# A change to a kernel

A Trainium2 kernel in Tile. Each change is traced through the code before it is run; then its result is given, and at the end why.

## The reference

~~~python
import math
import jax, jax.numpy as jnp
from jax import lax
import numpy as np
D_MODEL = 1024
BATCH = 1
SEQ = 1024
DEPTH = 1
ATTN_WIDTH = D_MODEL // 2
SSM_WIDTH = D_MODEL - ATTN_WIDTH
HEAD_DIM = 64
N_Q_HEADS = ATTN_WIDTH // HEAD_DIM
N_KV_HEADS = 2
Q_PER_KV = N_Q_HEADS // N_KV_HEADS
KV_WIDTH = N_KV_HEADS * HEAD_DIM
WINDOW = 128
BLOCK = 128
SSM_GROUP = 16
N_SSM_GROUPS = SSM_WIDTH // SSM_GROUP
STATE = 64
D_FF = 4 * D_MODEL
IN_WIDTH = ATTN_WIDTH + 2 * KV_WIDTH + SSM_WIDTH
N_MOD = 6
EPS = 1e-6
NEG_INF = -1e30
DT_MIN = 1e-3
DT_MAX = 1e-1
kernel_name = "hymba_swa_s5_sqrelu_adaln"
def rmsnorm(x, g):
    xf = x.astype(jnp.float32)
    y = xf * lax.rsqrt(jnp.mean(xf * xf, axis=-1, keepdims=True) + EPS)
    return (y * g.astype(jnp.float32)).astype(x.dtype)
def alibi_slopes():
    s = 2.0 ** (-8.0 * np.arange(1, N_Q_HEADS + 1) / N_Q_HEADS)
    return jnp.asarray(s, dtype=jnp.float32).reshape(N_KV_HEADS, Q_PER_KV)
def sliding_window_attention(q, k, v, sinks):
    b, l = q.shape[0], q.shape[1]
    nb = l // BLOCK
    qb = q.reshape(b, nb, BLOCK, N_KV_HEADS, Q_PER_KV, HEAD_DIM)
    def band(t):
        t = t.reshape(b, l, N_KV_HEADS, HEAD_DIM)
        tp = jnp.pad(t, ((0, 0), (BLOCK, 0), (0, 0), (0, 0)))
        tb = tp.reshape(b, nb + 1, BLOCK, N_KV_HEADS, HEAD_DIM)
        return jnp.concatenate([tb[:, :-1], tb[:, 1:]], axis=2)
    kb, vb = band(k), band(v)
    scores = jnp.einsum('bnqhgd,bnshd->bnhgqs', qb, kb).astype(jnp.float32) * (HEAD_DIM ** -0.5)
    r = jnp.arange(BLOCK)[:, None]
    j = jnp.arange(2 * BLOCK)[None, :]
    diff = BLOCK + r - j
    key_pos = (jnp.arange(nb)[:, None, None] - 1) * BLOCK + j[None]
    valid = ((diff >= 0) & (diff < WINDOW))[None] & (key_pos >= 0)
    bias = -alibi_slopes()[:, :, None, None] * diff.astype(jnp.float32)
    scores = jnp.where(valid[None, :, None, None], scores + bias, NEG_INF)
    sink = jnp.broadcast_to(sinks.astype(jnp.float32).reshape(1, 1, N_KV_HEADS, Q_PER_KV, 1, 1),
                            scores.shape[:-1] + (1,))
    probs = jax.nn.softmax(jnp.concatenate([scores, sink], axis=-1), axis=-1)[..., :-1]
    out = jnp.einsum('bnhgqs,bnshd->bnqhgd', probs.astype(v.dtype), vb)
    return out.reshape(b, l, ATTN_WIDTH)
def s5_mixer(u, lam_re, lam_im, log_dt, b_re, b_im, c_re, c_im, d_skip, w_glu, b_glu):
    bsz, l = u.shape[0], u.shape[1]
    uf = u.astype(jnp.float32)
    ug = uf.reshape(bsz, l, N_SSM_GROUPS, SSM_GROUP)
    dt = jnp.exp(log_dt.astype(jnp.float32))[:, None]
    lr = lam_re.astype(jnp.float32)
    li = lam_im.astype(jnp.float32)
    mag = jnp.exp(lr * dt)
    ang = li * dt
    ab_r = mag * jnp.cos(ang)
    ab_i = mag * jnp.sin(ang)
    nr = ab_r - 1.0
    ni = ab_i
    den = lr * lr + li * li
    f_r = (nr * lr + ni * li) / den
    f_i = (ni * lr - nr * li) / den
    br = b_re.astype(jnp.float32)
    bi = b_im.astype(jnp.float32)
    bb_r = f_r[..., None] * br - f_i[..., None] * bi
    bb_i = f_r[..., None] * bi + f_i[..., None] * br
    bu_r = jnp.einsum('blgc,gpc->blgp', ug, bb_r)
    bu_i = jnp.einsum('blgc,gpc->blgp', ug, bb_i)
    a_r = jnp.broadcast_to(ab_r, bu_r.shape)
    a_i = jnp.broadcast_to(ab_i, bu_i.shape)
    def combine(e1, e2):
        a1r, a1i, b1r, b1i = e1
        a2r, a2i, b2r, b2i = e2
        return (a2r * a1r - a2i * a1i,
                a2r * a1i + a2i * a1r,
                a2r * b1r - a2i * b1i + b2r,
                a2r * b1i + a2i * b1r + b2i)
    _, _, h_r, h_i = lax.associative_scan(combine, (a_r, a_i, bu_r, bu_i), axis=1)
    y = (jnp.einsum('blgp,gcp->blgc', h_r, c_re.astype(jnp.float32))
         - jnp.einsum('blgp,gcp->blgc', h_i, c_im.astype(jnp.float32)))
    y = y.reshape(bsz, l, SSM_WIDTH) + d_skip.astype(jnp.float32) * uf
    z = jax.nn.gelu(y).astype(u.dtype)
    return z * jax.nn.sigmoid(z @ w_glu + b_glu)
def setup_inputs(seed: int = 0) -> dict:
    key = jax.random.key(seed)
    ks = jax.random.split(key, 32)
    f32 = jnp.float32
    def nrm(k, shape, scale):
        return jax.random.normal(k, shape, f32) * scale
    def gain(k, shape):
        return 1.0 + 0.05 * jax.random.normal(k, shape, f32)
    L, G, P, C = DEPTH, N_SSM_GROUPS, STATE, SSM_GROUP
    n_idx = jnp.arange(P, dtype=f32)[None, None, :]
    return {
        "x": nrm(ks[0], (BATCH, SEQ, D_MODEL), 1.0),
        "c": nrm(ks[1], (BATCH, D_MODEL), 1.0),
        "w_ada": nrm(ks[2], (L, D_MODEL, N_MOD * D_MODEL), 0.5 * D_MODEL ** -0.5),
        "b_ada": nrm(ks[3], (L, N_MOD * D_MODEL), 0.02),
        "pre_mix_g": gain(ks[4], (L, D_MODEL)),
        "w_in": nrm(ks[5], (L, D_MODEL, IN_WIDTH), D_MODEL ** -0.5),
        "attn_sinks": nrm(ks[6], (L, N_Q_HEADS), 0.5),
        "lam_re": -0.5 * jnp.exp(0.05 * jax.random.normal(ks[7], (L, G, P), f32)),
        "lam_im": math.pi * n_idx + 0.01 * jax.random.normal(ks[8], (L, G, P), f32),
        "log_dt": jax.random.uniform(ks[9], (L, G), f32, math.log(DT_MIN), math.log(DT_MAX)),
        "b_re": nrm(ks[10], (L, G, P, C), (2.0 * C) ** -0.5),
        "b_im": nrm(ks[11], (L, G, P, C), (2.0 * C) ** -0.5),
        "c_re": nrm(ks[12], (L, G, C, P), (2.0 * P) ** -0.5 * 4.0),
        "c_im": nrm(ks[13], (L, G, C, P), (2.0 * P) ** -0.5 * 4.0),
        "d_skip": nrm(ks[14], (L, SSM_WIDTH), 1.0),
        "w_glu": nrm(ks[15], (L, SSM_WIDTH, SSM_WIDTH), SSM_WIDTH ** -0.5),
        "b_glu": nrm(ks[16], (L, SSM_WIDTH), 0.02),
        "attn_out_g": gain(ks[17], (L, ATTN_WIDTH)),
        "ssm_out_g": gain(ks[18], (L, SSM_WIDTH)),
        "w_out": nrm(ks[19], (L, D_MODEL, D_MODEL), D_MODEL ** -0.5),
        "post_mix_g": gain(ks[20], (L, D_MODEL)),
        "pre_mlp_g": gain(ks[21], (L, D_MODEL)),
        "w_mlp_in": nrm(ks[22], (L, D_MODEL, D_FF), D_MODEL ** -0.5),
        "w_mlp_out": nrm(ks[23], (L, D_FF, D_MODEL), D_FF ** -0.5),
        "post_mlp_g": gain(ks[24], (L, D_MODEL)),
    }
def reference(x, c, w_ada, b_ada, pre_mix_g, w_in, attn_sinks, lam_re, lam_im, log_dt,
              b_re, b_im, c_re, c_im, d_skip, w_glu, b_glu, attn_out_g, ssm_out_g, w_out,
              post_mix_g, pre_mlp_g, w_mlp_in, w_mlp_out, post_mlp_g):
    c_act = jax.nn.silu(c)
    split_pts = [ATTN_WIDTH, ATTN_WIDTH + KV_WIDTH, ATTN_WIDTH + 2 * KV_WIDTH]
    for i in range(DEPTH):
        mod = c_act @ w_ada[i] + b_ada[i]
        sh1, sc1, g1, sh2, sc2, g2 = [m[:, None, :] for m in jnp.split(mod, N_MOD, axis=-1)]
        h = rmsnorm(x, pre_mix_g[i]) * (1.0 + sc1) + sh1
        proj = h @ w_in[i]
        q, k, v, u = jnp.split(proj, split_pts, axis=-1)
        attn = sliding_window_attention(q, k, v, attn_sinks[i])
        ssm = s5_mixer(u, lam_re[i], lam_im[i], log_dt[i], b_re[i], b_im[i], c_re[i], c_im[i],
                       d_skip[i], w_glu[i], b_glu[i])
        heads = jnp.concatenate([rmsnorm(attn, attn_out_g[i]), rmsnorm(ssm, ssm_out_g[i])], axis=-1)
        mixed = heads @ w_out[i]
        x = x + g1 * rmsnorm(mixed, post_mix_g[i])
        h = rmsnorm(x, pre_mlp_g[i]) * (1.0 + sc2) + sh2
        f = jnp.square(jax.nn.relu(h @ w_mlp_in[i])) @ w_mlp_out[i]
        x = x + g2 * rmsnorm(f, post_mlp_g[i])
    return x
_drawn_inputs = setup_inputs
def setup_inputs(seed=0):
    import zlib
    import numpy as np
    out = dict(_drawn_inputs(seed))
    spreads = {}
    factors = {'pre_mix_g': 3.466,
     'attn_sinks': 3.321,
     'lam_re': 8.0,
     'b_glu': 8.0,
     'attn_out_g': 5.806,
     'ssm_out_g': 5.423,
     'post_mix_g': 3.548,
     'pre_mlp_g': 3.499,
     'post_mlp_g': 4.282}
    for name, (base, spread) in spreads.items():
        noise = np.random.default_rng([zlib.crc32(name.encode()), seed]).standard_normal(out[name].shape)
        drawn = base * np.exp(spread * noise) if base else spread * noise
        out[name] = __import__('jax').numpy.asarray(drawn.astype(out[name].dtype))
    for name, factor in factors.items():
        out[name] = (out[name] * factor).astype(out[name].dtype)
    return out
~~~

## The kernel

This version passes the check below. Parts that the changes do not touch are left out, as marked.

~~~python
import math
from contextlib import ExitStack
import concourse.bass as bass
import concourse.tile as tile
from concourse import mybir
from concourse._compat import with_exitstack
from concourse.masks import make_identity
F32 = mybir.dt.float32
F32R = mybir.dt.float32r
BF16 = mybir.dt.bfloat16
AF = mybir.ActivationFunctionType
ALU = mybir.AluOpType
AX = mybir.AxisListType
P = 128
D = 1024
S = 1024
NT = 8
KC = 8
FF = 4096
NF = FF // P
G = 32
CI = 16
NST = 64
W = 512
EPS = 1e-6
BIG = 1e31
SLOPES = [2.0 ** (-(h + 1)) for h in range(8)]
@with_exitstack
def tile_hymba(ctx: ExitStack, tc: tile.TileContext, x, c, w_ada, b_ada, pre_mix_g, w_in,
               attn_sinks, lam_re, lam_im, log_dt, b_re, b_im, c_re, c_im, d_skip, w_glu,
               b_glu, attn_out_g, ssm_out_g, w_out, post_mix_g, pre_mlp_g, w_mlp_in,
               w_mlp_out, post_mlp_g, out, dbg=None):
    nc = tc.nc
    V, A, PL, T, SY = nc.vector, nc.scalar, nc.gpsimd, nc.tensor, nc.sync
    x = x[0].rearrange("(c j) d -> j c d", j=NT)
    out = out[0].rearrange("(c j) d -> j c d", j=NT)
    w_ada, w_in, w_glu, w_out = w_ada[0], w_in[0], w_glu[0], w_out[0]
# ... lines 38 to 46 left out
    def ct(shape, dt, name):
        return cp.tile(shape, dt, tag=name, name=nm(name))
    def slot(tag, shape, dt, name):
        return sp.tile(shape, dt, tag=tag, name=nm(name))
    NBANK = {"A": 4, "B": 2, "C": 1, "D": 1}
    def ps(tag, name="ps"):
        return pp.tile([P, 512], F32, tag=tag, name=nm(name), bufs=NBANK[tag])
    rot = [0]
    def psR(tags, name="pr"):
        rot[0] += 1
        return ps(tags[rot[0] % len(tags)], name)
    def mark(name):
        if dbg is not None and "_marks" in dbg:
            dbg["_marks"].append((name, nc.cur_bb.bb.instructions[-1].name))
    def bc(ap, axis, n):
# ... lines 62 to 64 left out
        return a.broadcast_to(sh)
    def f32(ap):
        return ap.bitcast(F32)
    def mm3(ps, lh, ll, rh, rl, first, last):
        T.matmul(ps, lh, rh, start=first, stop=False)
        T.matmul(ps, lh, rl, start=False, stop=False)
        T.matmul(ps, ll, rh, start=False, stop=last)
# ... lines 72 to 81 stand in the diff
    PL.dma_start(ldt, log_dt.rearrange("o g -> g o"))
    PL.dma_start(lam[:, 0], lam_re[0])
    PL.dma_start(lam[:, 1], lam_im[0])
# ... lines 85 to 96 stand in the diff
    w_ada_k = w_ada.rearrange("(q p) (s k f) -> p q s k f", p=P, s=6, f=P)
    wur = slot("S4", [P, 2, 512], F32, "wur")
    ad = {}
    def pin(ins):
        tc.keep_in_program_order(ins)
    def load_x(j):
        pin(SY.dma_start(xn[j // 4][:, j % 4, :], x[j]))
    def load_k(k):
        ad[k] = []
        for q in range(2):
            a = slot((("S0", "S1"), ("S2", "S3"), ("S6", "G2S"))[k % 3][q], [P, 4, 2, P], F32, "ad")
# ... lines 108 to 120 stand in the diff
    V.memset(ones, 1.0)
    sgn = ct([P, 2], F32, "sgn")
    V.memset(sgn[0:64, 0:1], 1.0)
    V.memset(sgn[64:128, 0:1], -1.0)
    V.memset(sgn[0:64, 1:2], -1.0)
    V.memset(sgn[64:128, 1:2], 1.0)
    nhalf = ct([P, 16], F32, "nhalf")
    V.memset(nhalf, -0.5)
# ... lines 129 to 135 stand in the diff
    cact = ct([P, KC], F32, "cact")
    A.activation(cact, cT, AF.Tanh, scale=0.5)
    V.tensor_scalar(cact, cact, 0.5, 0.5, op0=MUL, op1=ADD)
    tt(V, cact, cact, cT, MUL)
    bsc = ct([P, 2, KC], F32, "bsc")
    V.tensor_scalar(bsc[:, 0], bT[:, 8:16], 1.0, None, op0=ADD)
    V.tensor_scalar(bsc[:, 1], bT[:, 32:40], 1.0, None, op0=ADD)
    def rsqrt(o, i):
        PL.tensor_scalar(o, i, EPS, None, op0=ADD)
# ... lines 145 to 171 left out
    def params1():
# ... lines 173 to 191 left out
        pps = ps("C", "pps")
        for o in range(4):
            T.transpose(pps[:, o * G:(o + 1) * G], pk[:, o].rearrange("p a b -> p (a b)"), ident[0:G, 0:G])
        V.tensor_copy(par, pps[:, 0:4 * G].rearrange("p (o g) -> p o g", o=4))
    mark("pre-mix norm")
    ms = ct([P, NT], F32, "ms")
    rr = ct([P, NT], F32, "rr")
    def norm_x(j):
# ... lines 200 to 218 stand in the diff
    def cpow(w, n):
        m = 1
        while m < n:
            a_r, a_i = bc(w[:, 0, m - 1], 1, m), bc(w[:, 1, m - 1], 1, m)
            b_r, b_i = w[:, 0, 0:m], w[:, 1, 0:m]
            o_r, o_i = w[:, 0, m:2 * m], w[:, 1, m:2 * m]
            t = tw[:, 0:m]
            tt(V, o_r, b_r, a_r, MUL)
            tt(V, t, b_i, a_i, MUL)
            tt(V, o_r, o_r, t, SUB)
            tt(V, o_i, b_r, a_i, MUL)
            tt(V, t, b_i, a_r, MUL)
# ... lines 231 to 242 stand in the diff
        tt(PL, tb, braw[:, 1], fib, MUL)
        tt(PL, bb[:, 0], bb[:, 0], tb, ADD)
        tt(PL, bb[:, 1], braw[:, 1], frb, MUL)
        tt(PL, tb, braw[:, 0], fib, MUL)
        tt(PL, bb[:, 1], bb[:, 1], tb, SUB)
        V.tensor_copy(pw[:, :, 0], par[:, 0:2])
        cpow(pw, 8)
# ... lines 250 to 256 stand in the diff
    bgl = ct([P, 4], F32, "bgl")
    nsk = ct([P, 8], F32, "nsk")
    Ft = slot("B6", [P, G, P], F32, "F")
    def f_group(qg):
        gs = slice(4 * qg, 4 * qg + 4)
        eq = S5[:, 3072:3584].rearrange("p (g s c) -> p g s c", g=4, s=8)
        e2 = S5[:, 3584:4096].rearrange("p (g s c) -> p g s c", g=4, s=8)
# ... lines 264 to 273 stand in the diff
        A.activation(Ft[:, gs].rearrange("p g n -> p (g n)"), fps, AF.Copy)
    mark("startup")
    G1 = ct([P, KC], F32, "G1")
# ... lines 277 to 284 stand in the diff
    def u_step(j, k):
        if k == 0:
            ups[j] = ps("A", "u")
        h, o = j // 4, (j % 4) * P
        mm3(ups[j], hh[h][:, k, o:o + P], hl[h][:, k, o:o + P], wuh[:, k, :], wul[:, k, :],
            k == 0, k == KC - 1)
    def h_step(k, h):
        tp = ps("B", "xt")
        for jj in range(4):
            T.transpose(tp[:, jj * P:(jj + 1) * P], xn[h][:, jj, k * P:(k + 1) * P], ident)
# ... lines 295 to 319 stand in the diff
            for q in range(2):
                src = ad[k][q][:, i].rearrange("p s f -> p (s f)")
                sc = cact[:, 4 * q + i:4 * q + i + 1]
                if i == 0:
                    V.tensor_scalar(accs[q], src, sc, None, op0=MUL)
                else:
                    V.scalar_tensor_tensor(accs[q], src, sc, accs[q], op0=MUL, op1=ADD)
# ... lines 327 to 348 left out
    for k in range(KC):
        h_step(k, 1)
    usb = slot("B8", [P, G, 8, CI], F32, "usb")
    for j in range(8):
        if j >= 4:
            for k in range(KC):
                u_step(j, k)
# ... lines 356 to 361 stand in the diff
            T.transpose(tp[:, g * P:(g + 1) * P], usb[:, 4 * qg + g].rearrange("p s c -> p (s c)"), ident)
        A.activation(U[:, 4 * qg:4 * qg + 4].rearrange("p g n -> p (g n)"), tp, AF.Copy)
    for qg in range(8):
        vp = psR("AABABAC", "vp")
# ... lines 366 to 372 stand in the diff
    qT = slot("B5", [P, 4, 8, P], F32, "qT")
    kT = slot("S4", [P, 8, P], F32, "kT")
    vT = slot("S6", [P, 8, P], F32, "vT")
    for m in [4, 5, 0, 1, 2, 3]:
        wr = slot("S0", [P, KC, P], F32, "wr")
        whi = slot("S1", [P, KC, P], F32R, "whi")
        wlo = slot("S2", [P, KC, P], F32R, "wlo")
        for kk in range(0, KC, 4):
# ... lines 381 to 389 left out
        pq = [ps("A", "pq") for _ in range(2)]
# ... lines 391 to 397 left out
    qw = slot("G2S", [P, 2, 16, G], F32, "qw")
# ... lines 399 to 401 left out
    Vv = Vs.rearrange("p g (C d) -> p g C d", d=16)
# ... lines 403 to 405 left out
    H = st[:, 512:768].rearrange("p (C g) -> p C g", g=G)
# ... lines 407 to 420 left out
    for C in range(1, 7):
        tt(V, u1, H[:, C - 1], B_r, MUL)
        tt(V, u2[0:64], H[64:128, C - 1], B_i[64:128], MUL)
        tt(V, u2[64:128], H[0:64, C - 1], B_i[0:64], MUL)
        tt(V, u1, u1, Vv[:, :, C, 15], ADD)
        tt(V, H[:, C], u1, u2, ADD)
        V.tensor_copy(Hs[0:64, C], H[64:128, C])
        V.tensor_copy(Hs[64:128, C], H[0:64, C])
# ... lines 429 to 440 stand in the diff
        gs = slice(8 * qg, 8 * qg + 8)
        shp = [P, 8, 8, CI]
        pwr = pw[:, 0, :, gs].rearrange("p s g -> p g s").unsqueeze(3).broadcast_to(shp)
        pwi = pw[:, 1, :, gs].rearrange("p s g -> p g s").unsqueeze(3).broadcast_to(shp)
        tt(PL, Gs[:, gs], bc(cst[:, 0, gs], 2, 8), pwr, MUL)
        tt(PL, tg, bc(cst[:, 1, gs], 2, 8), pwi, MUL)
        tt(PL, Gs[:, gs], Gs[:, gs], tg, ADD)
    Kt = slot("B8", [CI, G, P], F32, "K")
    for qg in range(8):
        kp = psR("CB", "kp")
        for g in range(4):
            gg = 4 * qg + g
            T.matmul(kp[0:CI, g * P:g * P + CI], bb[:, 0, gg], cst[:, 0, gg], start=True, stop=True)
            T.matmul(kp[0:CI, g * P + CI:(g + 1) * P], bb[:, 0, gg],
                     Gs[:, gg, 0:7].rearrange("p s c -> p (s c)"), start=True, stop=True)
        A.activation(Kt[:, 4 * qg:4 * qg + 4].rearrange("p g n -> p (g n)"), kp[0:CI], AF.Copy)
    dps = psR("CB", "dps")
# ... lines 458 to 464 stand in the diff
    A.activation(Tt, bc(ident, 1, G), AF.Copy, scale=0.0)
    for s in range(8):
# ... lines 467 to 492 stand in the diff
        acc = slot(tag, [P, D], F32, "macc")
        ab = slot(raw, [P, 2, 512], F32, "adm")
        for q in range(KC):
            for h in range(2):
                sl = slice(h * 512, h * 512 + 512)
                SY.dma_start(ab[:, h], w_ada_m[q, s, :, sl])
                if q == 0:
                    V.tensor_scalar(acc[:, sl], ab[:, h], cact[:, 0:1], None, op0=MUL)
                else:
                    V.scalar_tensor_tensor(acc[:, sl], ab[:, h], cact[:, q:q + 1], acc[:, sl],
                                           op0=MUL, op1=ADD)
        return acc
    G2 = ct([P, KC], F32, "G2")
    sh2 = ct([P, KC], F32, "sh2")
    for s in (3, 4):
        acc = ada_acc(s, "G1S", "S3")
        mp = ps("D", "mp")
        for k in range(KC):
            T.matmul(mp[:, k:k + 1], acc[:, k * P:(k + 1) * P], ones[:, 0:1], start=True, stop=True)
        if s == 3:
            tt(V, sh2, mp[:, 0:KC], bT[:, 24:32], ADD)
        else:
            tt(V, G2, mp[:, 0:KC], bsc[:, 1], ADD)
            tt(V, G2, G2, g_mlp, MUL)
    def gate(s, tag, gain, raw, tmp_tag):
        acc = ada_acc(s, tag, raw)
        brow = slot(tmp_tag, [1, D], F32, "brow")
        SY.dma_start(brow, b_ada[:, s * D:(s + 1) * D])
        tt(V, acc[0:1], acc[0:1], brow, ADD)
        gb = slot(tmp_tag, [P, D], F32, "gb")
        SY.dma_start(gb, gain[0].partition_broadcast(P))
        for h in range(2):
            gp = ps("D", "gp")
            sl = slice(h * 512, h * 512 + 512)
            T.matmul(gp, ones, acc[:, sl], start=True, stop=True)
            tt(V, gb[:, sl], gp, gb[:, sl], MUL)
        V.tensor_copy(acc, gb)
# ... lines 530 to 542 stand in the diff
    zh = slot("B6", [P, 4, S], F32R, "zh")
# ... lines 544 to 576 stand in the diff
    ssa = slot("S5", [P, S], F32, "ssa")
    ssav = ssa.rearrange("p (j n l) -> p j n l", j=8, n=8)
    def scores(u):
        n, kv = u // 2, u % 2
        k0 = 0 if n else 1
# ... lines 582 to 603 stand in the diff
        V.reciprocal(den, den)
        for i in range(4):
            V.tensor_scalar(Sb[:, i, 128 * k0:], Sb[:, i, 128 * k0:], den[:, i:i + 1], None, op0=MUL)
    def probs_t(u):
        n, kv = u // 2, u % 2
# ... lines 609 to 634 stand in the diff
           sq[:, 1].rearrange("p (j l) -> p j l", j=8), ADD)
    sss = slot("S6", [P, S], F32, "sss")
    w_glu_m = w_glu.rearrange("(k p) (m f) -> p k m f", p=P, f=P)
    glw = {}
    wgr = slot("S0", [P, 2, 4, P], F32, "wgr")
    zsb = slot("S2", [P, 2, 512], F32, "zs")
    def glu_w(m):
        wr = wgr[:, m % 2]
# ... lines 643 to 648 left out
    def glu(m, h):
        whi, wlo = glw[m]
        gp = ps("D", "gl")
        sl = slice(h * 512, h * 512 + 512)
        for k in range(4):
            mm3(gp, whi[:, k, :], wlo[:, k, :], zh[:, k, sl], zl[:, k, sl], k == 0, k == 3)
        sg = sgb[:, h]
        A.activation(sg, gp, AF.Tanh, scale=0.5, bias=bgl[:, m:m + 1])
        V.tensor_scalar(sg, sg, 0.5, 0.5, op0=MUL, op1=ADD)
# ... lines 658 to 665 stand in the diff
            tt(PL, sg, sg, sg, MUL)
            tt(PL, sss[:, sl], sss[:, sl], sg, ADD)
    ra = ct([P, 16], F32, "ra")
    def rms(v, ss):
        rp = ps("D", "rp")
# ... lines 671 to 675 left out
    woh, wol, wor = {}, {}, {}
    def wout_load(v, i):
        wr = wor[v, i] = slot(("S0", "S3", "S1", "S2")[i], [P, D], F32, "wor")
# ... lines 679 to 684 left out
    def wout_split(v, i):
        g = (g_att, g_ssm)[v][:, i:i + 1]
        wr = wor[v, i]
# ... lines 688 to 692 left out
    for n in range(8):
# ... lines 694 to 697 left out
                scores(u + 2)
            probs_t(u)
        values(n)
        if n < 4:
            glu(n, 0)
# ... lines 703 to 711 stand in the diff
            wout_split(1, n - 4)
            wout_load(0, n - 4)
    mark("rms, wout")
    rms(0, ssa)
    wol[0] = slot("B5", [P, 4, D], F32R, "wol")
    for i in range(4):
# ... lines 718 to 724 stand in the diff
        h, o = j // 4, (j % 4) * P
        full = slot("S3", [P, KC, P], F32, "h2f")
        for q in range(2):
            tp = psR("BC", "x2t")
            for i in range(4):
                k = 4 * q + i
                T.transpose(tp[:, i * P:(i + 1) * P], mx_[:, k * P:(k + 1) * P], ident)
# ... lines 732 to 738 left out
    for j in range(NT):
        h, o = j // 4, (j % 4) * P
        xin = slot("S4", [P, D], F32, "xin")
        SY.dma_start(xin, x[j])
        mx_ = slot(("S6", "S7")[j % 2], [P, D], F32, "mix")
        po = {}
        for v in (1, 0):
            for nh in range(2):
# ... lines 747 to 758 stand in the diff
                    V.scalar_tensor_tensor(mx_[:, sl], p_, ra[:, j:j + 1], mx_[:, sl], op0=MUL, op1=ADD)
        if pend is not None:
            h2_part(*pend)
        jc = slice(j, j + 1)
        A.activation(junk, mx_, AF.Square, scale=1.0 / 32.0, accum_out=m1s[:, 0, jc])
        rsqrt(m1s[:, 1, jc], m1s[:, 0, jc])
        V.scalar_tensor_tensor(mx_, mx_, m1s[:, 1, jc], g1p, op0=MUL, op1=MUL)
        tt(PL if j < 6 else V, xin, xin, mx_, ADD)
        SY.dma_start(xs[j], xin)
        A.activation(junk, xin, AF.Square, scale=1.0 / 32.0, accum_out=m1s[:, 2, jc])
        rsqrt(m1s[:, 3, jc], m1s[:, 2, jc])
        V.tensor_scalar(mx_, xin, m1s[:, 3, jc], None, op0=MUL)
# ... lines 771 to 778 stand in the diff
    f2s = {}
    def mlp_w(ci):
        b = ci % 2
        wr = slot("S0", [P, KC, P], F32, "w1r")
        SY.dma_start(wr, w1c[ci])
        whi = slot(("S1", "S5")[b], [P, KC, P], F32R, "w1h")
        wlo = slot("S2" if b == 0 else ("G2S" if ci == 1 else "S4"), [P, KC, P], F32R, "w1l")
# ... lines 786 to 792 stand in the diff
        tt(V, t[:, 3], wr2, f32(t[:, 2]), SUB)
    def mlp_in(ci, h):
        b = ci % 2
        whi, wlo = w1t[ci]
        t = f2s[ci]
        sl = slice(h * 512, h * 512 + 512)
        p_ = ps("A", "fi")
# ... lines 800 to 807 left out
    def mlp_out(cs, last):
        for j in range(NT):
# ... lines 810 to 813 left out
            for nh in range(2):
                sl = slice(nh * 512, nh * 512 + 512)
                p_ = psR("BBCD", "fo")
# ... lines 817 to 826 left out
            if last:
# ... lines 828 to 831 left out
                for nh in range(2):
                    sl = slice(nh * 512, nh * 512 + 512)
# ... lines 834 to 838 left out
    for h in range(2):
        for ci in range(2):
            mlp_in(ci, h)
    for b in range(NF // 2 - 2):
        mlp_w(2 * b + 2)
        mlp_in(2 * b + 2, 0)
        mlp_in(2 * b + 2, 1)
        if b == 1:
            g2p = gate(5, "G2S", post_mlp_g, "S6", "S7")
        mlp_out([2 * b, 2 * b + 1], False)
        mlp_w(2 * b + 3)
        mlp_in(2 * b + 3, 0)
        mlp_in(2 * b + 3, 1)
    for ci in (NF - 2, NF - 1):
        mlp_w(ci)
        mlp_in(ci, 0)
        mlp_in(ci, 1)
    mlp_out([NF - 4, NF - 3, NF - 2, NF - 1], True)
# ... lines 857 to 860 left out
def kernel(**inputs):
# ... lines 862 to 868 left out
    for name in _INS:
        a = _np.ascontiguousarray(inputs[name])
        arrays[f"in_{name}_dram"] = a
        args.append(nc.dram_tensor(f"in_{name}_dram", a.shape, _mybir.dt.from_np(a.dtype), kind="ExternalInput").ap())
    for i, (shape, dtype) in enumerate(_OUTS):
        dt = _mybir.dt.from_np(_np.dtype(dtype))
        args.append(nc.dram_tensor(f"out_{i}_dram", shape, dt, kind="ExternalOutput").ap())
# ... lines 876 to 880 left out
~~~

## The check

Each version is built for the chip and then run in the instruction-level simulator with its race detector on. The run must end, and the outputs must be finite and agree with the reference within bounds. A version can fail by a data race, a semaphore race, a deadlock, NaN or inf, wrong values, a read of memory that it has not written, or a refusal by the build. The simulator fills memory that was never written with NaN and refuses most reads of bytes that still belong to an earlier tile. Tile gives a tile its slot at its first write; tiles of one tag take their slots in the order in which the code first writes them, while other ready work may be reordered; a deadlock over slots is found when the kernel is built.

## Change 1, to the kernel above

~~~diff
--- before.py
+++ after.py
@@ -72,10 +72,10 @@
     def tt(e, o, a, b, op):
         e.tensor_tensor(o, a, b, op=op)
     MUL, ADD, SUB = ALU.mult, ALU.add, ALU.subtract
-    vrow = slot("G2S", [P, 2, P], F32, "vrow")
-    A.dma_start(vrow[0:8, 0], c.rearrange("o (r f) -> (o r) f", f=P))
-    A.dma_start(vrow[8:56, 0], b_ada.rearrange("o (r f) -> (o r) f", f=P))
-    A.dma_start(vrow[56:64, 0], pre_mix_g.rearrange("o (r f) -> (o r) f", f=P))
+    vrow = slot("G2S", [P, P], F32, "vrow")
+    A.dma_start(vrow[0:8], c.rearrange("o (r f) -> (o r) f", f=P))
+    A.dma_start(vrow[8:56], b_ada.rearrange("o (r f) -> (o r) f", f=P))
+    A.dma_start(vrow[56:64], pre_mix_g.rearrange("o (r f) -> (o r) f", f=P))
     prm = slot("S7", [G, 16, NST], F32, "prm")
     lam = prm[:, 0:2]
     ldt = ct([G, 1], F32, "ldt")
@@ -85,12 +85,13 @@
     dsk = ct([G, CI], F32, "dsk")
     snk = ct([P, 8], F32, "snk")
     def small_loads():
-        A.dma_start(vrow[0:8, 1], pre_mlp_g.rearrange("o (r f) -> (o r) f", f=P))
-        A.dma_start(vrow[8:12, 1], b_glu.rearrange("o (r f) -> (o r) f", f=P))
+        vrow = S5[:, 3840:3968]
+        A.dma_start(vrow[0:8], pre_mlp_g.rearrange("o (r f) -> (o r) f", f=P))
+        A.dma_start(vrow[8:12], b_glu.rearrange("o (r f) -> (o r) f", f=P))
         for kv in range(2):
-            A.dma_start(vrow[12:16, 1, kv * 64:kv * 64 + 64],
+            A.dma_start(vrow[12:16, kv * 64:kv * 64 + 64],
                         attn_out_g[0].rearrange("(k i d) -> k i d", k=2, i=4)[kv])
-        A.dma_start(vrow[16:20, 1], ssm_out_g.rearrange("o (r f) -> (o r) f", f=P))
+        A.dma_start(vrow[16:20], ssm_out_g.rearrange("o (r f) -> (o r) f", f=P))
         A.dma_start(dsk, d_skip[0].rearrange("(g c) -> g c", c=CI))
         A.dma_start(snk, attn_sinks[0].partition_broadcast(P))
     xn = [slot(f"B{8 + h}", [P, 4, D], F32, "xn") for h in range(2)]
@@ -108,13 +109,15 @@
             for s in range(2):
                 pin(SY.dma_start(a[:, :, s, :], w_ada_k[:, 4 * q:4 * q + 4, s, k, :]))
             ad[k].append(a)
-        if k < 2:
-            load_wu(k)
     def load_wu(k):
         pin(SY.dma_start(wur[:, k % 2], w_in[k * P:(k + 1) * P, 768:1280]))
-    for j in range(4):
-        load_x(j)
+    load_x(0)
+    load_x(1)
     load_k(0)
+    load_x(2)
+    load_x(3)
+    for k in range(2):
+        load_wu(k)
     ident = ct([P, P], F32, "ident")
     make_identity(nc, ident)
     ones = ct([P, P], F32, "ones")
@@ -129,7 +132,7 @@
     junk = ct([P, D], BF16, "junk")
     vt = ct([P, 84], F32, "vt")
     vps = ps("D")
-    T.transpose(vps[:, 0:64], vrow[0:64, 0], ident[0:64, 0:64])
+    T.transpose(vps[:, 0:64], vrow[0:64], ident[0:64, 0:64])
     V.tensor_copy(vt[:, 0:64], vps[:, 0:64])
     cT, bT = vt[:, 0:8], vt[:, 8:56]
     g_mix, g_mlp, bglu, g_att, g_ssm = vt[:, 56:64], vt[:, 64:72], vt[:, 72:76], vt[:, 76:80], vt[:, 80:84]
@@ -200,19 +203,28 @@
         t = xn[j // 4][:, j % 4, :]
         A.activation(junk, t, AF.Square, scale=1.0 / 32.0, accum_out=ms[:, j:j + 1])
         rsqrt(rr[:, j:j + 1], ms[:, j:j + 1])
-        A.activation(t, t, AF.Copy, scale=rr[:, j:j + 1])
+        if j < 2:
+            V.tensor_scalar(t, t, rr[:, j:j + 1], None, op0=MUL)
+        else:
+            A.activation(t, t, AF.Copy, scale=rr[:, j:j + 1])
+    def w_split(k):
+        wr = wur[:, k % 2]
+        A.activation(wuh[:, k, :], wr, AF.Copy)
+        tt(PL, wul[:, k, :], wr, f32(wuh[:, k, :]), SUB)
+    wuh = slot("B4", [P, KC, 512], F32R, "wuh")
+    wul = slot("B5", [P, KC, 512], F32R, "wul")
     for j in range(4):
         norm_x(j)
+        if j == 2:
+            w_split(0)
     mark("SSM parameters 2")
     S5 = slot("B7", [P, 4096], F32, "s5")
     braw = S5[:, 0:1024].rearrange("p (v g c) -> p v g c", v=2, g=G)
-    craw = S5[:, 1024:2048].rearrange("p (v q n) -> p v q n", v=2, q=4)
+    craw = S5[:, 1024:1536].rearrange("p (q n) -> p q n", q=4)
     def c_loads():
-        for v in range(2):
-            for h in range(2):
-                src = (c_re, c_im)[v ^ h][0]
-                pin(SY.dma_start(craw[:, v, :, 64 * h:64 * h + 64],
-                                 src.rearrange("(q g) c n -> (g c) q n", q=4)))
+        for h in range(2):
+            src = (c_re, c_im)[h][0]
+            pin(SY.dma_start(craw[:, :, 64 * h:64 * h + 64], src.rearrange("(q g) c n -> (g c) q n", q=4)))
     bb = S5[:, 2048:3072].rearrange("p (v g c) -> p v g c", v=2, g=G)
     pw = ct([P, 2, 8, G], F32, "pw")
     tw = S5[:, 3584:3840].rearrange("p (s g) -> p s g", s=8)
@@ -231,12 +243,12 @@
             tt(V, o_i, o_i, t, ADD)
             m *= 2
     def b_loads():
-        for v in range(2):
-            for h in range(2):
-                src = (b_re, b_im)[v ^ h][0]
-                pin(SY.dma_start(braw[64 * h:64 * h + 64, v], src.rearrange("g p c -> p g c")))
+        for h in range(2):
+            src = (b_re, b_im)[h][0]
+            pin(SY.dma_start(braw[64 * h:64 * h + 64, 0], src.rearrange("g p c -> p g c")))
     def params2():
-        V.tensor_scalar(braw[:, 1], braw[:, 1], sgn[:, 1:2], None, op0=MUL)
+        A.activation(braw[0:64, 1], braw[64:128, 0], AF.Copy, scale=-1.0)
+        A.activation(braw[64:128, 1], braw[0:64, 0], AF.Copy)
         tb = S5[:, 3072:3584].rearrange("p (g c) -> p g c", g=G)
         frb, fib = bc(fr, 2, CI), bc(fi, 2, CI)
         tt(PL, bb[:, 0], braw[:, 0], frb, MUL)
@@ -250,7 +262,7 @@
     def vecs2():
         small_loads()
         vps = ps("C", "vps")
-        T.transpose(vps[:, 0:20], vrow[0:20, 1], ident[0:20, 0:20])
+        T.transpose(vps[:, 0:20], S5[0:20, 3840:3968], ident[0:20, 0:20])
         V.tensor_copy(vt[:, 64:84], vps[:, 0:20])
         V.tensor_scalar(bgl, bglu, 0.5, None, op0=MUL)
         V.tensor_scalar(nsk, snk, -1.0, None, op0=MUL)
@@ -264,10 +276,10 @@
         shp = [P, 4, 7, CI]
         pwr = pw[:, 0, 0:7, gs].rearrange("p s g -> p g s").unsqueeze(3).broadcast_to(shp)
         pwi = pw[:, 1, 0:7, gs].rearrange("p s g -> p g s").unsqueeze(3).broadcast_to(shp)
-        PL.tensor_copy(eq[:, :, 0, :], bb[:, 0, gs])
+        A.activation(eq[:, :, 0, :], bb[:, 0, gs], AF.Copy)
         tt(PL, eq[:, :, 1:8], bc(bb[:, 0, gs], 2, 7), pwr, MUL)
         tt(PL, e2[:, :, 1:8], bc(bb[:, 1, gs], 2, 7), pwi, MUL)
-        tt(PL, eq[:, :, 1:8], eq[:, :, 1:8], e2[:, :, 1:8], ADD)
+        tt(V, eq[:, :, 1:8], eq[:, :, 1:8], e2[:, :, 1:8], ADD)
         fps = ps("C", "fps")
         for g in range(4):
             T.transpose(fps[:, g * P:(g + 1) * P], eq[:, g].rearrange("p s c -> p (s c)"), ident)
@@ -277,8 +289,6 @@
     sh1 = ct([P, KC], F32, "sh1")
     hh = [slot(f"B{0 + h}", [P, KC, 512], F32R, "h1h") for h in range(2)]
     hl = [slot(f"B{2 + h}", [P, KC, 512], F32R, "h1l") for h in range(2)]
-    wuh = slot("B4", [P, KC, 512], F32R, "wuh")
-    wul = slot("B5", [P, KC, 512], F32R, "wul")
     acc1 = slot("G1S", [P, 2, 2, 2 * P], F32, "acc1")
     hf = slot("S5", [P, 2, 512], F32, "hf")
     ups = {}
@@ -295,25 +305,22 @@
         full = hf[:, k % 2]
         A.activation(full, tp, AF.Identity, scale=G1[:, k:k + 1], bias=sh1[:, k:k + 1])
         A.activation(hh[h][:, k, :], full, AF.Copy)
-        tt(V, hl[h][:, k, :], full, f32(hh[h][:, k, :]), SUB)
+        tt((PL, V)[h], hl[h][:, k, :], full, f32(hh[h][:, k, :]), SUB)
     load_k(1)
     load_k(2)
     for k in range(KC):
-        if 2 < k + 1 < KC:
-            load_k(k + 1)
-        if k == 2:
-            load_x(4)
-        if k == 3:
-            b_loads()
-        if 4 <= k < 7:
-            load_x(k + 1)
-        if k == 7:
-            c_loads()
-        wr = wur[:, k % 2]
-        A.activation(wuh[:, k, :], wr, AF.Copy)
-        tt(PL, wul[:, k, :], wr, f32(wuh[:, k, :]), SUB)
         if k + 2 < KC:
             load_wu(k + 2)
+        if k + 3 < KC:
+            load_k(k + 3)
+        if k == 2:
+            b_loads()
+        if k == 7:
+            for j in range(4, 8):
+                load_x(j)
+            c_loads()
+        if k:
+            w_split(k)
         aps = ps("D", "aps")
         accs = [acc1[:, k % 2, q] for q in range(2)]
         for i in range(4):
@@ -356,6 +363,7 @@
         A.activation(usb[:, :, 7 - j, :], ups[j].rearrange("p (g c) -> p g c", g=G), AF.Copy)
     U = slot("B9", [P, G, P], F32, "U")
     Vs = slot("B4", [P, G, P], F32, "Vs")
+    V.memset(Vs[:, :, 0:1], 0.0)
     for qg in range(8):
         tp = psR("AABABAC", "ut")
         for g in range(4):
@@ -366,7 +374,7 @@
         for g in range(4):
             T.matmul(vp[:, g * P:(g + 1) * P], Ft[:, 4 * qg + g, :], U[:, 4 * qg + g, :],
                      start=True, stop=True)
-        A.activation(Vs[:, 4 * qg:4 * qg + 4].rearrange("p g n -> p (g n)"), vp, AF.Copy)
+        A.activation(Vs[:, 4 * qg:4 * qg + 4, 1:P], vp.rearrange("p (g n) -> p g n", g=4)[:, :, 0:P - 1], AF.Copy)
     mark("qkv")
     w_in_q = w_in[:, 0:W].rearrange("(k p) (v i d) -> p k v i d", p=P, v=2, d=64)
     w_in_k = w_in[:, W:W + 256].rearrange("(k p) (m f) -> p k m f", p=P, f=P)
@@ -429,12 +437,12 @@
     V.tensor_scalar(Hs[:, 0:7], Hs[:, 0:7], -1.0, None, op0=MUL)
     mark("SSM tables")
     cst = S5[:, 0:1024].rearrange("p (v g c) -> p v g c", v=2, g=G)
-    for v in range(2):
-        cps = psR("CB", "cps")
-        for q in range(4):
-            T.transpose(cps[:, q * P:(q + 1) * P], craw[:, v, q, :], ident)
-        V.tensor_scalar(cst[:, v].rearrange("p g c -> p (g c)"), cps,
-                        sgn[:, 0:1] if v == 0 else -1.0, None, op0=MUL)
+    cps = ps("C", "cps")
+    for q in range(4):
+        T.transpose(cps[:, q * P:(q + 1) * P], craw[:, q, :], ident)
+    V.tensor_scalar(cst[:, 0].rearrange("p g c -> p (g c)"), cps, sgn[:, 0:1], None, op0=MUL)
+    A.activation(cst[0:64, 1], cst[64:128, 0], AF.Copy)
+    A.activation(cst[64:128, 1], cst[0:64, 0], AF.Copy, scale=-1.0)
     Gs = slot("B6", [P, G, 8, CI], F32, "Gs")
     for qg in range(4):
         tg = S5[:, 3072:4096].rearrange("p (g s c) -> p g s c", g=8, s=8)
@@ -458,7 +466,7 @@
     T.transpose(dps[0:CI, 0:G], dsk, ident[0:G, 0:G])
     dsT = ct([CI, G], F32, "dsT")
     V.tensor_copy(dsT, dps[0:CI, 0:G])
-    kd = slot("S5", [CI, G, CI], F32, "kd")
+    kd = S5[0:CI, 1536:2048].rearrange("p (g c) -> p g c", g=G)
     tt(PL, kd, bc(ident[0:CI, 0:CI], 1, G), bc(dsT, 2, CI), MUL)
     tt(PL, Kt[:, :, 0:CI], Kt[:, :, 0:CI], kd, ADD)
     Tt = slot("B7", [P, G, P], F32, "T")
@@ -467,26 +475,21 @@
         j = 7 - s
         SY.dma_start(Tt[CI * s:CI * s + CI, :, CI * j:P], Kt[:, :, 0:P - CI * j])
     mark("correction")
-    Sv_t = slot("B8", [P, G, P], F32, "Sprev")
-    Sv = Sv_t.rearrange("p g (C d) -> p g C d", d=16)
-    V.memset(Sv[:, :, 0, 0:1], 0.0)
-    V.tensor_copy(Sv[:, :, 0, 1:16], Vv[:, :, 0, 0:15])
-    V.tensor_copy(Sv[:, :, 1:8, 0], H[:, 0:7].rearrange("p C g -> p g C"))
-    m2 = [slot("S5", [P, 1024], F32, "m2"), slot("S1", [P, 1024], F32, "m2")]
-    for qg in range(4):
-        E_ = PL if qg % 2 == 0 else V
-        gs = slice(8 * qg, 8 * qg + 8)
-        shp = [P, 8, 7, 15]
+    m2 = slot("S5", [P, 2, 448], F32, "m2")
+    for qg in range(8):
+        p_ = qg % 3 == 0
+        E_ = PL if p_ else V
+        gs = slice(4 * qg, 4 * qg + 4)
+        shp = [P, 4, 7, 16]
         hb = H[:, 0:7, gs].rearrange("p C g -> p g C").unsqueeze(3).broadcast_to(shp)
         hsb = Hs[:, 0:7, gs].rearrange("p C g -> p g C").unsqueeze(3).broadcast_to(shp)
-        qr = qw[:, 0, 0:15, gs].rearrange("p d g -> p g d").unsqueeze(2).broadcast_to(shp)
-        qi = qw[:, 1, 0:15, gs].rearrange("p d g -> p g d").unsqueeze(2).broadcast_to(shp)
-        o = Sv[:, gs, 1:8, 1:16]
-        m = m2[qg % 2][:, 0:840].rearrange("p (g C d) -> p g C d", g=8, C=7)
-        tt(E_, o, hb, qr, MUL)
-        tt(E_, m, hsb, qi, MUL)
-        tt(E_, o, o, m, ADD)
-        tt(V, o, o, Vv[:, gs, 1:8, 0:15], ADD)
+        qr = qw[:, 0, :, gs].rearrange("p d g -> p g d").unsqueeze(2).broadcast_to(shp)
+        qi = qw[:, 1, :, gs].rearrange("p d g -> p g d").unsqueeze(2).broadcast_to(shp)
+        o = Vv[:, gs, 1:8, :]
+        m = m2[:, int(p_)].rearrange("p (g C d) -> p g C d", g=4, C=7)
+        for a_, b_ in ((hb, qr), (hsb, qi)):
+            tt(E_, m, a_, b_, MUL)
+            tt(E_, o, o, m, ADD)
     mark("bg ada")
     w_ada_m = w_ada.rearrange("(q p) (s f) -> q s p f", p=P, s=6)
     def ada_acc(s, tag, raw):
@@ -530,13 +533,13 @@
         return acc
     g1p = gate(2, "G1S", post_mix_g, "S3", "S3")
     mark("SSM output")
-    z = slot("B4", [P, 8, W], F32, "z")
+    z = slot("B8", [P, 8, W], F32, "z")
     for qg in range(8):
-        yp = psR("BBC", "yp")
+        yp = ps("C", "yp")
         for g in range(4):
             gg = 4 * qg + g
             T.matmul(yp[:, g * P:(g + 1) * P], U[:, gg, :], Tt[:, gg, :], start=True, stop=False)
-            T.matmul(yp[:, g * P:(g + 1) * P], Sv_t[:, gg, :], Gs[:, gg].rearrange("p s c -> p (s c)"),
+            T.matmul(yp[:, g * P:(g + 1) * P], Vs[:, gg, :], Gs[:, gg].rearrange("p s c -> p (s c)"),
                      start=False, stop=True)
         A.activation(z[:, :, 64 * qg:64 * qg + 64].rearrange("p i (g o) -> p g i o", g=4),
                      yp.rearrange("p (g i o) -> p g i o", g=4, i=8), AF.Gelu_apprx_tanh)
@@ -544,33 +547,38 @@
     zl = slot("B7", [P, 4, S], F32R, "zl")
     for f in range(4):
         for h in range(2):
-            tp = psR("BBC", "zt")
+            tp = ps("C", "zt")
             for i in range(4):
                 T.transpose(tp[:, i * P:(i + 1) * P], z[:, 4 * h + i, f * P:(f + 1) * P], ident)
             sl = slice(h * 512, h * 512 + 512)
             A.activation(zh[:, f, sl], tp, AF.Copy)
             tt(V, zl[:, f, sl], tp, f32(zh[:, f, sl]), SUB)
-    hdh = [slot(("B2", "B8")[h], [P, KC, 512], F32R, "hdh") for h in range(2)]
-    hdl = [slot(("B3", "B9")[h], [P, KC, 512], F32R, "hdl") for h in range(2)]
+    hd = [[slot((("B2", "B3"), ("B9", "B4"))[v][h], [P, 2, 4, 512], F32R, "hd") for h in range(2)]
+          for v in range(2)]
     mark("attention constants")
     SB = slot("B0", [P, 4, 1024], F32, "SB")
-    PB = slot("B1", [P, 2, 2, 2, 512], F32, "PB")
-    rf = SB[:, 3, 0:256].rearrange("p (h q) -> p h q", h=2)
-    tmp = SB[:, 3, 256:512].rearrange("p (h q) -> p h q", h=2)
-    dtab = SB[:, 3, 512:768].rearrange("p (h q) -> p h q", h=2)
+    PB = slot("B1", [P, 4, 1024], F32, "PB")
+    rf = SB[:, 2, 0:256].rearrange("p (h q) -> p h q", h=2)
+    tmp = SB[:, 2, 256:512].rearrange("p (h q) -> p h q", h=2)
+    dtab = SB[:, 2, 512:768].rearrange("p (h q) -> p h q", h=2)
+    tb16 = SB[:, 3].bitcast(BF16)
+    slI = tb16[:, 0:1024].rearrange("p (i q) -> p i q", i=8)
+    dt16 = tb16[:, 1024:1280]
     sgb = slot("G2S", [P, 2, 512], F32, "sg")
     PL.iota(rf.rearrange("p h (j l) -> p h j l", j=8), [[-128, 2], [-1, 8], [-8, 16]], base=128,
             channel_multiplier=0, allow_small_or_imprecise_dtypes=True)
+    for i in range(8):
+        V.tensor_scalar(slI[:, i], ident, -8.0 * SLOPES[i], None, op0=MUL)
     rc = ct([P, 1], F32, "rc")
     tt(V, tmp[:, 1], rf[:, 1], ident, MUL)
     V.tensor_reduce(rc, tmp[:, 1], axis=AX.X, op=ADD, negate=True)
     V.tensor_scalar(dtab, rf, rc, None, op0=ADD)
     V.tensor_scalar(tmp, dtab, 0.0, None, op0=ALU.is_lt)
     V.scalar_tensor_tensor(tmp, dtab, 128.0, tmp, op0=ALU.is_ge, op1=ADD)
-    V.scalar_tensor_tensor(dtab, tmp, BIG, dtab, op0=MUL, op1=ADD)
-    Vt = slot("S7", [P, 8, P], F32, "Vt")
+    V.scalar_tensor_tensor(dt16.rearrange("p (h q) -> p h q", h=2), tmp, BIG, dtab, op0=MUL, op1=ADD)
+    Vt = PB[:, 3].rearrange("p (n d) -> p n d", n=8)
     for n in range(0, 8, 4):
-        tp = psR("BBC", "vt")
+        tp = ps("B", "vt")
         for i in range(4):
             T.transpose(tp[:, i * P:(i + 1) * P], vT[:, n + i, :], ident)
         V.tensor_copy(Vt[:, n:n + 4].rearrange("p n d -> p (n d)"), tp)
@@ -582,22 +590,24 @@
         Sb = SB[:, u % 3].rearrange("p (i k) -> p i k", i=4)
         st_ = ct([P, 3, 4], F32, f"sm{u % 4}")
         nmx, den, es = st_[:, 0], st_[:, 1], st_[:, 2]
+        sc = []
         for i2 in range(2):
             sps = ps("A", "sc")
             for i in range(2):
                 ii = 2 * i2 + i
                 o = sps[:, 256 * i + 128 * k0:256 * i + 256]
+                T.matmul(o, slI[:, 4 * kv + ii], dt16[:, 128 * k0:], start=True, stop=False)
                 T.matmul(o, qT[64 * kv:64 * kv + 64, ii, n, :],
                          kT[64 * kv:64 * kv + 64, n - 1 + k0:n + 1, :].rearrange("p n k -> p (n k)"),
-                         start=True, stop=True)
-                V.scalar_tensor_tensor(Sb[:, ii, 128 * k0:], dtab[:, k0:].rearrange("p h k -> p (h k)"),
-                                       -8.0 * SLOPES[4 * kv + ii], o, op0=MUL, op1=ADD)
-        V.tensor_reduce(nmx, Sb[:, :, 128 * k0:], axis=AX.X, op=ALU.max)
+                         start=False, stop=True)
+                sc.append(o)
+            V.tensor_reduce(nmx[:, 2 * i2:2 * i2 + 2], sps.rearrange("p (i k) -> p i k", i=2)[:, :, 128 * k0:],
+                            axis=AX.X, op=ALU.max)
         hs = slice(4 * kv, 4 * kv + 4)
         V.scalar_tensor_tensor(nmx, nmx, -0.125, nsk[:, hs], op0=MUL, op1=ALU.min)
         tt(V, es, nmx, snk[:, hs], ADD)
         for i in range(4):
-            A.activation(Sb[:, i, 128 * k0:], Sb[:, i, 128 * k0:], AF.Exp, scale=0.125,
+            A.activation(Sb[:, i, 128 * k0:], sc[i], AF.Exp, scale=0.125,
                          bias=nmx[:, i:i + 1], accum_out=den[:, i:i + 1])
         A.activation(es, es, AF.Exp)
         tt(V, den, den, es, ADD)
@@ -609,26 +619,25 @@
         k0 = 0 if n else 1
         Sb = SB[:, u % 3].rearrange("p (i k) -> p i k", i=4)
         for hk in range(k0, 2):
-            tp = psR("BBC", "pt")
+            tp = ps("B", "pt")
             for i in range(4):
                 T.transpose(tp[:, i * P:(i + 1) * P], Sb[:, i, hk * P:(hk + 1) * P], ident)
-            A.activation(PB[:, n % 2, kv, hk], tp, AF.Copy)
+            A.activation(PB[:, u % 3, 512 * hk:512 * hk + 512], tp, AF.Copy)
     def values(n):
         k0 = 0 if n else 1
-        PT = PB[:, n % 2]
         op = ps("A", "pv")
-        for hk in range(k0, 2):
-            for kv in range(2):
-                T.matmul(op[64 * kv:64 * kv + 64, :], Vt[:, n - 1 + hk, 64 * kv:64 * kv + 64], PT[:, kv, hk],
-                         start=(hk == k0), stop=(hk == 1))
+        for kv in range(2):
+            PT = PB[:, (2 * n + kv) % 3]
+            for hk in range(k0, 2):
+                T.matmul(op[64 * kv:64 * kv + 64, :], Vt[:, n - 1 + hk, 64 * kv:64 * kv + 64],
+                         PT[:, 512 * hk:512 * hk + 512], start=(hk == k0), stop=(hk == 1))
         ov = op.rearrange("p (i j l) -> p i j l", i=4, j=8)
         for h in range(2):
             js = slice(4 * h, 4 * h + 4)
-            oh = hdh[h].rearrange("p k (j n l) -> p k j n l", j=4, n=8)[:, 0:4, :, n, :]
-            ol = hdl[h].rearrange("p k (j n l) -> p k j n l", j=4, n=8)[:, 0:4, :, n, :]
+            oh, ol = [hd[0][h][:, e].rearrange("p k (j n l) -> p k j n l", j=4, n=8)[:, :, :, n, :] for e in range(2)]
             A.activation(oh, ov[:, :, js], AF.Copy)
             tt(V, ol, ov[:, :, js], f32(oh), SUB)
-        sq = PT[:, 0, 0].rearrange("p (i q) -> p i q", i=4) if k0 == 0 else PT[:, 0, 1].rearrange("p (i q) -> p i q", i=4)
+        sq = PB[:, 2 * n % 3, 512:1024].rearrange("p (i q) -> p i q", i=4)
         A.activation(sq.rearrange("p i q -> p (i q)"), op, AF.Square)
         tt(PL, sq[:, 0:2], sq[:, 0:2], sq[:, 2:4], ADD)
         tt(PL, ssav[:, :, n, :], sq[:, 0].rearrange("p (j l) -> p j l", j=8),
@@ -658,8 +667,8 @@
         zs = zsb[:, h]
         tt(PL, zs, f32(zh[:, m, sl]), f32(zl[:, m, sl]), ADD)
         tt(PL, sg, sg, zs, MUL)
-        A.activation(hdh[h][:, 4 + m, :], sg, AF.Copy)
-        tt(V, hdl[h][:, 4 + m, :], sg, f32(hdh[h][:, 4 + m, :]), SUB)
+        A.activation(hd[1][h][:, 0, m], sg, AF.Copy)
+        tt(V, hd[1][h][:, 1, m], sg, f32(hd[1][h][:, 0, m]), SUB)
         if m == 0:
             tt(PL, sss[:, sl], sg, sg, MUL)
         else:
@@ -703,9 +712,9 @@
             glu(n, 1)
         if n == 4:
             rms(1, sss)
-            woh[1] = slot("B7", [P, 4, D], F32R, "woh")
-            wol[1] = slot("B6", [P, 4, D], F32R, "wol")
-            woh[0] = slot("B4", [P, 4, D], F32R, "woh")
+            woh[1] = slot("B8", [P, 4, D], F32R, "woh")
+            wol[1] = slot("B7", [P, 4, D], F32R, "wol")
+            woh[0] = slot("B6", [P, 4, D], F32R, "woh")
             for i in range(4):
                 wout_load(1, i)
         if 4 <= n:
@@ -718,7 +727,7 @@
         wout_split(0, i)
     mark("output projection")
     h2h = [slot(("B0", "B2")[h], [P, KC, 512], F32R, "h2h") for h in range(2)]
-    h2l = [slot(("B1", "B3")[h], [P, KC, 512], F32R, "h2l") for h in range(2)]
+    h2l = [slot(("B1", "B9")[h], [P, KC, 512], F32R, "h2l") for h in range(2)]
     xs = dp.tile([NT, P, D], F32, name="xs")
     m1s = ct([P, 4, NT], F32, "m1s")
     def h2_part(j, mx_):
@@ -747,12 +756,10 @@
                 sl = slice(nh * 512, nh * 512 + 512)
                 p_ = po[v, nh] = ps("A", "po")
                 for i in range(4):
-                    kk = 4 * v + i
-                    T.matmul(p_, hdh[h][:, kk, o:o + P], woh[v][:, i, sl], start=i == 0, stop=False)
-                    T.matmul(p_, hdl[h][:, kk, o:o + P], woh[v][:, i, sl], start=False, stop=False)
+                    T.matmul(p_, hd[v][h][:, 0, i, o:o + P], woh[v][:, i, sl], start=i == 0, stop=False)
+                    T.matmul(p_, hd[v][h][:, 1, i, o:o + P], woh[v][:, i, sl], start=False, stop=False)
                 for i in range(4):
-                    kk = 4 * v + i
-                    T.matmul(p_, hdh[h][:, kk, o:o + P], wol[v][:, i, sl], start=False, stop=i == 3)
+                    T.matmul(p_, hd[v][h][:, 0, i, o:o + P], wol[v][:, i, sl], start=False, stop=i == 3)
                 if v == 1:
                     A.activation(mx_[:, sl], p_, AF.Copy, scale=ra[:, 8 + j:9 + j])
                 else:
@@ -771,8 +778,8 @@
         pend = (j, mx_)
     h2_part(*pend)
     mark("MLP")
-    acc = [slot(("B8", "B9")[h], [P, 4, D], F32, "facc") for h in range(2)]
-    fr_ = slot("B4", [P, 4, S], F32, "ftmp")
+    acc = [slot(("B3", "B4")[h], [P, 4, D], F32, "facc") for h in range(2)]
+    fr_ = slot("B8", [P, 4, S], F32, "ftmp")
     w1c = w1.rearrange("(k p) (c f) -> c p k f", p=P, f=P)
     w2c = w2.rearrange("(c p) d -> c p d", p=P)
     w1t = {}
@@ -786,7 +793,7 @@
         A.activation(whi, wr, AF.Copy)
         tt(V, wlo, wr, f32(whi), SUB)
         w1t[ci] = (whi, wlo)
-        t = f2s[ci] = slot("B0" if ci == NF - 1 else ("B5", "B6", "B7")[ci % 3], [P, 4, S], F32R, "f2w2")
+        t = f2s[ci] = slot("B0" if ci == NF - 1 else ("B7", "B6", "B5")[ci % 3], [P, 4, S], F32R, "f2w2")
         wr2 = slot("S3", [P, D], F32, "w2r")
         SY.dma_start(wr2, w2c[ci])
         A.activation(t[:, 2], wr2, AF.Copy)
~~~

### Trace

1. The diff, in order.
 - `vrow` (G2S) shrinks to [P, P]. The late vectors move to `S5[:, 3840:3968]` (B7).
 - Loads are reordered: x0, x1, `load_k(0)`, x2, x3, then `load_wu(0)`, `load_wu(1)`.
 - `norm_x` uses V for j < 2. `w_split` is new, and `wuh`/`wul` (B4/B5) are created earlier.
 - `craw`/`braw` load one half. The other half comes from A copies.
 - `f_group` moves two ops to A and V.
 - The k loop: `load_wu(k + 2)` and `load_k(k + 3)` stand at its top, `w_split(k)` follows, `load_x(4..7)` moves to k = 7.
 - `Vs` (B4) is stored shifted by one column, and the correction is in place with `m2` (S5).
 - `kd` moves into S5's columns 1536:2048. `z` moves to B8. `hd` takes B2, B3, B9, B4.
 - The ALiBi bias becomes a bf16 matmul. PB has three slots plus `Vt`.
 - `woh`, `wol`, `h2l`, `facc`, `ftmp` and `f2w2` change tags.

2. `vrow`. c fills rows 0:8, b_ada 8:56, pre_mix_g 56:64, and the transpose reads `vrow[0:64]`. The second set fills rows 0:20 of `S5[:, 3840:3968]`, and the transpose reads exactly `S5[0:20, 3840:3968]`. `tw` ends at 3840. `e2` covers 3584:4096 and overlaps, but it is the same tile, so accesses are ordered by trace order. `S5` is a closure name assigned before any visible call could need it; the call of `vecs2` is left out.

3. `w_split(0)` at j == 2 reads `wur[:, 0]`. Its writer `load_wu(0)` is traced earlier. `wuh` and `wul` are created just above the loop. This closes.

4. The k loop. `load_wu(k)` writes `wur[:, k % 2]` from rows `k * P:(k + 1) * P`; `w_split(k)` reads `wur[:, k % 2]`. Does the load at the top overwrite what the split still needs? By hand:
 - Before the loop: half 0 = chunk 0, half 1 = chunk 1. `w_split(0)` has consumed chunk 0.
 - k = 0: `load_wu(2)` puts chunk 2 in half 0. `if k:` is false. Good.
 - k = 1: `load_wu(3)` writes `wur[:, 3 % 2]`, half 1. Chunk 1 has not been split. Then `w_split(1)` reads half 1, which is chunk 3.
 - k = 2: `load_wu(4)` overwrites half 0 and chunk 2 is lost. `w_split(2)` reads chunk 4.
 - k = 5: `load_wu(7)`, then `w_split(5)` reads chunk 7.
 - k = 6: 8 < 8 is false. Half 0 holds chunk 6 from k = 4, so the split is right. k = 7: half 1 holds chunk 7, right.

 The old body ran its split first and `load_wu(k + 2)` after it. Dependencies follow the traced order: `w_split(1)` has a read-after-write on `load_wu(3)`. There is no race; the wrong chunk is read on every schedule.

5. The effect. `wuh[:, 1..5]` hold w_in row chunks 3, 4, 5, 6, 7 in place of 1 to 5. `u_step` multiplies `hh[h][:, k, ...]` by `wuh[:, k, :]`. Five of eight contraction chunks of u use foreign rows, all finite and of the same scale. u feeds the whole SSM branch, then `woh[1]` and the residual.

6. `load_k(k + 3)` has the same placement. At k = 0 it makes new tiles in S0 and S1 while `ad[0]` is read lower down. Here the tiles are separate objects: `ad[0]` keeps its own handle, and its release depends on all its accessors, so the new DMA waits for V's reads of `ad[0]`. Can that be a cycle? Those reads need `ad[0]`, `cact` and `acc1`, none of them behind the waiting DMA. `load_wu(3)` is pinned behind `load_k(3)`, and `w_split(1)` behind it, but V's reads of `ad[1]` do not need the split. No cycle is visible. `wur`, one tile written by hand halves, has no such protection.

7. `load_x(4..7)` at k = 7. The callers of `norm_x(4..7)` stand in left-out lines. The printed `h_step(k, 1)` runs after the loop. An earlier caller cannot be judged.

8. b and c tables. Old `braw[:, 1]` was b_im × -1 in 0:64 and b_re in 64:128; the new A copies give -b_im and b_re. Old `cst[:, 1]` was -c_im, -c_re. The new low half copies `cst[64:128, 0]` = -c_im, the high half negates c_re. Equal. All are SBUF operands starting at 0 or 64, and the source columns are written before.

9. Shifted scan. Column 0 is zeroed and columns 1:128 take inputs 0:127. A linear scan of the shifted sequence gives the previous state directly. `Sv[.., 1:16]` used `qw` 0:15 on positions 0 to 14, so index d belongs to position d, and the new code uses all 16. The local scan is left out, but H reads `Vv[:, :, C, 15]`, the shifted chunk's end, consistently. `m2` halves hold 4 × 7 × 16 = 448 columns. This closes.

10. `kd` at 1536:2048 misses `cst` (0:1024), `bb` (2048:3072) and `craw`, which ends at 1536. Tt takes B7 only after it. This closes.

11. Bias matmul. `slI` fills 1024 bf16 columns, `dt16` 1024:1280 of 2048. Slopes are powers of two and distances up to 255 are exact in bf16. Each `start=True` group closes before the next opens in the bank, so a cleared bit loses no sum. V's max and A's exp read PSUM, which both engines may. `scores(2)` overwrites `SB[:, 2]` after `rf`, `tmp` and `dtab` are spent; `slI` and `dt16` sit in `SB[:, 3]`, and u % 3 never reaches it.

12. PB. For n, slots 2n % 3 and (2n + 1) % 3 are distinct; `Vt` is slot 3. `sq` takes columns 512:1024 of the first after the matmuls read them.

13. Tags. z in B8 follows Kt. B9 and B4 follow U and Vs, whose last reads are the yp matmuls. `woh[1]` in B8 follows z, `wol[1]` in B7 follows zl, `woh[0]` in B6 follows zh, all after `glu` at n < 4. `h2l[1]` in B9 follows `hd[1][0]`, last read at j = 3; its first write is at j = 5. `facc` in B3 and B4 follows j = 7. No cycle is seen.

14. Weighing. Step 4 is certain on every schedule and finite. Step 6 yields no cycle, and step 7 hangs on lines not printed. Forecast: the build succeeds, the run ends cleanly, and the output departs from the reference because the u projection uses w_in chunks two places ahead for k = 1 to 5.

Verdict before the run: it gives wrong values (chance of passing: 3 in 100).

### Result

The version gave wrong values.

~~~text
output 0 (1, 1024, 1024): relative error 5.615e-01 (under 2e-2 is asked for); farthest at (0, 745, 249): 5.437533855438232 for -5.357644557952881
~~~

## Trying a fix

Step 4 found it: `load_wu(k + 2)` precedes `w_split(k)`. The finite 5.615e-01 error on output 0, against 2e-2, fits step 5's five foreign chunks. The repair must split each half before its reload; `load_k(k + 3)` makes separate tiles and can stay.

~~~diff
--- before.py
+++ after.py
@@ -310,4 +310,6 @@
     load_k(2)
     for k in range(KC):
+        if k:
+            w_split(k)
         if k + 2 < KC:
             load_wu(k + 2)
@@ -320,6 +322,4 @@
                 load_x(j)
             c_loads()
-        if k:
-            w_split(k)
         aps = ps("D", "aps")
         accs = [acc1[:, k % 2, q] for q in range(2)]
~~~

Each half of `wur` is now split before chunk k + 2 replaces it, so `wuh` and `wul` receive chunks 0 to 7. The pinned load gains a wait on `w_split(k)`, which needs only the earlier `load_wu(k)`, so no cycle is visible. No tile or byte is added. The large error could have hidden a smaller fault in the scan or attention, but steps 8 to 12 check by hand, so a pass is expected. Chance of passing: 90 in 100.

The patched version passed the check.

The run confirms that the order of split and reload was the fault, and that the rest of change 1, which the patch keeps, agrees within bounds in the simulator; the patched version was not run on a chip. The patch cures the fault and gives up the reload ahead of the split in the same half. "steps 8 to 12 check by hand" is too strong: step 9 leaves the local scan open.

## Why change 1 failed

The rule comes from the code: `wur` is one tile with two hand-indexed halves, and Tile orders accesses to it by program order, so a split reads whatever load into its half was written last before it. The kernel before the change was protected because each split stood before the reload of its half. A chip would be harmed as well, since the ordered program itself computes with the wrong weights; not run.

The trace in hindsight. Step 4 decided it, and a recount confirms its indices. Step 7 rested on left-out callers of `norm_x`, and step 9 on a left-out local scan. The patched version keeps `load_x(4)` to `load_x(7)` at k = 7 and the shifted `Vs`, and it passed, so both doubts close for the simulator. The doubt in step 6 about a cycle closes too: the failing version ran to the end, and so did the patched version. The trace named no second fault, and the runs showed none.

To carry over. When a prefetch into a hand-indexed double buffer moves within a loop, work out (k + 2) % 2 against k % 2 and check that the read of chunk k stands before the load of chunk k + 2 in program order; the automatic ordering keeps whatever order is written.
